# A change to a kernel

A Trainium2 kernel in raw Bass. Each change is traced through the code before it is run; then its result is given, and at the end why.

## The inputs

From the reference program:

~~~python
D_MODEL = 1024
BATCH = 1
SEQ = 1024
DEPTH = 1
HEAD_DIM = 64
ATTN_GROUPS = ((128, 1), (512, 4), (2048, 16))
HEADS_PER_GROUP = 4
N_ATTN_HEADS = HEADS_PER_GROUP * len(ATTN_GROUPS)
ATTN_WIDTH = N_ATTN_HEADS * HEAD_DIM
ATTN_OUT_WIDTH = HEADS_PER_GROUP * HEAD_DIM
LRU_WIDTH = D_MODEL
LRU_BLOCKS = 16
LRU_BLOCK_WIDTH = LRU_WIDTH // LRU_BLOCKS
LRU_C = 8.0
CONV_WIDTH = 4
N_EXPERTS = 16
CAPACITY_FACTOR = 2
EXPERT_FF = 2 * D_MODEL
ROPE_THETA = 10000.0
NORM_EPS = 1e-6
NEG_INF = -1e30
IN_WIDTH = 3 * ATTN_WIDTH + 2 * LRU_WIDTH + 2 * D_MODEL
IN_SPLITS = (ATTN_WIDTH, 2 * ATTN_WIDTH, 3 * ATTN_WIDTH, 3 * ATTN_WIDTH + LRU_WIDTH,
             3 * ATTN_WIDTH + 2 * LRU_WIDTH, 3 * ATTN_WIDTH + 2 * LRU_WIDTH + D_MODEL)
kernel_name = 'hybrid_dilated_attn_rglru_ec_moe_block'
~~~

The reference program's inputs, by name, type and shape:

~~~text
x: float32 [1, 1024, 1024]
c: float32 [1, 1024]
positions: int32 [1, 1024]
w_ada: float32 [1, 1024, 6144]
b_ada: float32 [1, 6144]
norm1_w: float32 [1, 1024]
w_in: float32 [1, 1024, 6400]
q_norm_w: float32 [1, 12, 64]
k_norm_w: float32 [1, 12, 64]
conv_w: float32 [1, 4, 1, 1024]
conv_b: float32 [1, 1024]
lru_w_a: float32 [1, 2, 16, 64, 64]
lru_b_a: float32 [1, 2, 1024]
lru_w_x: float32 [1, 2, 16, 64, 64]
lru_b_x: float32 [1, 2, 1024]
lru_lambda: float32 [1, 2, 1024]
w_attn_branch: float32 [1, 256, 1024]
w_lru_branch: float32 [1, 1024, 1024]
w_out: float32 [1, 1024, 1024]
norm2_w: float32 [1, 1024]
w_router: float32 [1, 1024, 16]
w_gate: float32 [1, 16, 1024, 2048]
w_up: float32 [1, 16, 1024, 2048]
w_down: float32 [1, 16, 2048, 1024]
~~~

## The kernel

This version passes the check below. Parts that the changes do not touch are left out, as marked.

~~~python
from contextlib import ExitStack
import numpy as np
import concourse.bass as bass
from concourse import mybir
P = 128
F32 = mybir.dt.float32
F32R = mybir.dt.float32r
I32 = mybir.dt.int32
U32 = mybir.dt.uint32
ALU = mybir.AluOpType
ACT = mybir.ActivationFunctionType
AX = mybir.AxisListType
D = 1024
T = 1024
KC = D // P
TT = T // P
HALF = 512
HD = 64
GROUPS = 3
ROWS = 32
SLOTS = 4
AW = GROUPS * SLOTS * HD
QK_CHUNKS = AW // P
# ... lines 24 to 27 left out
NEG = -1e30
UNIT = 256
RAW = 3
IN_Q, IN_K, IN_V = 0, AW, 2 * AW
IN_XR = 3 * AW
# ... lines 33 to 41 stand in the diff
C_EPS = C_ONE + 1
# ... lines 43 to 51 stand in the diff
A_END = A_BADA + 48
B_CW, B_CB, B_BA, B_BX, B_LAM = 0, 32, 40, 56, 72
B_END = 88
def constants():
    c = np.zeros((P, C_END), np.float32)
    p = np.arange(P)
    c[:, C_ID:C_ID + P] = np.eye(P)
    c[:, C_ONE] = 1.0
# ... lines 60 to 71 stand in the diff
    c[:, C_PI2] = np.pi / 2
    return c
def fetch_plan():
    plan = [("ada", u, "dve") for u in range(8)]
    ada = lambda u: ("ada", u, "dve")
    plan += [("qk", 0, "dve"), ada(8)]
# ... lines 78 to 86 left out
class Build:
    def __init__(self, nc, ctx, dram):
        self.nc, self.ctx, self.dram = nc, ctx, dram
# ... lines 90 to 95 left out
        for kind, n, reader in self.plan:
            group = "ada" if kind == "ada" else "split" if kind in split_kinds else "pe"
# ... lines 98 to 118 left out
        self.raw = place.rearrange("p (s n) -> p s n", s=RAW)
        self.hi = self.sb("hi_ring", [P, 2, D], F32R, ctx)
        self.lo = self.sb("lo_ring", [P, 2, D], F32R, ctx)
    def sb(self, name, shape, dt=F32, ctx=None):
        return (ctx or self.ctx).enter_context(self.nc.sbuf_tensor(name, shape, dt))
    def ps(self, name, shape, ctx):
        return ctx.enter_context(self.nc.psum_tensor(name, shape, F32))
    def sem(self, name):
        return self.ctx.enter_context(self.nc.semaphore(name))
# ... lines 128 to 130 left out
        rows = lambda w: w.rearrange("(c p) n -> p c n", p=P)
# ... lines 132 to 183 left out
        raw = self.unit(kind, n)
# ... lines 185 to 234 left out
        self.eng, self.sem, self.n = eng, sem, 0
# ... lines 236 to 254 left out
        ins = b.nc.vector.scalar_tensor_tensor(out=a, in0=w[:, c, :], scalar=cact[:, c:c + 1], in1=a,
                                               op0=ALU.mult, op1=ALU.add)
# ... lines 257 to 262 left out
        last = b.nc.tensor.matmul(ps_mod[:, 2 * u + i:2 * u + i + 1], acc[:, u % 2, i * P:(i + 1) * P],
                                  ones_col, start=True, stop=True)
    last.then_inc(acc_free, 1)
def stage_norm(b, g):
    nc, d = b.nc, b.dram
    with ExitStack() as ctx:
# ... lines 269 to 287 left out
        const, par_a, par_b, mod, cact, acc = g.const, g.par_a, g.par_b, g.mod, g.cact, g.acc
# ... lines 289 to 350 left out
        def _(dve):
# ... lines 352 to 367 left out
            nc.vector.scalar_tensor_tensor(out=mod[:, 8:16], in0=mod[:, 8:16], scalar=1.0, in1=par_a[:, A_N1:A_N1 + 8],
                                           op0=ALU.add, op1=ALU.mult).then_inc(mod_ready, 1)
            dve.wait_ge(mod_ready, 1)
            def modulate(c):
# ... lines 372 to 375 left out
                nc.vector.tensor_scalar(h32[:, j % 4, :], ps_x[:, j % 4, :], mod[:, 8 + c:9 + c],
                                        mod[:, c:c + 1], ALU.mult, ALU.add).then_inc(h32_dve, 1)
# ... lines 378 to 385 left out
        def _(pe):
            pe.wait_ge(const_in, 16)
            pe.wait_ge(c_in, 16)
            nc.tensor.transpose(ps_par[:, 2 * P:2 * P + KC], rows_a[A_C:A_C + KC, :],
                                const[0:KC, C_ID:C_ID + KC]).then_inc(c_ps, 1)
# ... lines 391 to 395 left out
            nc.tensor.transpose(ps_par[:, P:P + B_END], rows_b[:, :],
                                const[0:B_END, C_ID:C_ID + B_END]).then_inc(par_ps, 1)
# ... lines 398 to 409 left out
def stage_qkv(b, g):
# ... lines 411 to 413 left out
    n_spread = 2 * n_qk
    vv_steps = [(r, m, t) for r in range(2) for m in ((0, 1, 2, 3) if r == 0 else (2, 3, 4, 5)) for t in range(4)]
    vv_last = (3, 5)
    with ExitStack() as ctx:
        pos_in, folded, trig = b.sem("pos_in"), b.sem("folded"), b.sem("trig")
        sq_ready, sum_done, swap_in = b.sem("sq_ready"), b.sem("head_sums"), b.sem("swap_in")
        rot_read, rotated = b.sem("rot_read"), b.sem("qk_rotated")
        std_ready, inverted, rstd_hi, rstd_lo = b.sem("qk_std"), b.sem("qk_rstd"), b.sem("rstd_hi"), b.sem("rstd_lo")
        spread_ps, normalised = b.sem("spread_ps"), b.sem("qk_normalised")
        v_ps, v_read, link, mod_ready = b.sem("v_ps"), b.sem("v_read"), b.sem("qkv_link"), b.sem("mod_ready")
        rot = b.sb("rotated", [P, T], ctx=ctx)
# ... lines 425 to 431 stand in the diff
        pos = g.attn_t[:, 0, :].bitcast(I32)
        ps_a = b.ps("ps_proj", [P, 4, HALF], ctx)
        ps_s = b.ps("ps_headsums", [P, 2, HALF], ctx)
        ps_r = b.ps("ps_spread", [P, HALF], ctx)
        ps_mod = b.ps("ps_mod1", [P, HALF], ctx)
        const, par_a, mod, cact, acc = g.const, g.par_a, g.mod, g.cact, g.acc
        proj_out = lambda j: ps_a[:, 2 * (j % 2):2 * (j % 2) + 2, :].rearrange("p a n -> p (a n)")
        spread = [ps_r[:, :], ps_s[:, 0, :], ps_s[:, 1, :]]
        lag = 6
        vv_item = lambda m: b.items[("vv", m // 2)] + m % 2
# ... lines 442 to 447 stand in the diff
        def _(sp):
            sp.dma_start(pos[:, :], d["positions"].to_broadcast([P, T])).then_inc(pos_in, 16)
            b.fetch_until(sp, "vv", 1)
            b.fetch_until(sp, "ada", 23)
        @block.scalar
        def _(act):
            for at in (0, ROWS):
                nc.scalar.activation(head_rows[at:at + ROWS, :, :],
                                     const[at:at + ROWS, C_ID + at:C_ID + at + n_heads].unsqueeze(2).to_broadcast(
                                         [ROWS, n_heads, HD]), ACT.Copy).then_inc(rstd_hi, 1)
            act.wait_ge(folded, 1)
            nc.scalar.activation(sin[:, :], angle[:, :], ACT.Sin, scale=const[:, C_SIGN:C_SIGN + 1]).then_inc(trig, 1)
            nc.scalar.activation(cos[:, :], angle[:, :], ACT.Abs).then_inc(trig, 1)
            act.wait_ge(trig, 2)
            nc.scalar.activation(cos[:, :], cos[:, :], ACT.Sin, scale=-1.0,
                                 bias=const[:, C_PI2:C_PI2 + 1]).then_inc(trig, 1)
            for j in range(n_qk):
# ... lines 465 to 467 left out
                if j >= 2:
                    act.wait_ge(rotated, j - 1)
                w = (A_QN if j < QK_CHUNKS else A_KN) + j % QK_CHUNKS
                nc.scalar.activation(square[:, :], proj_out(j), ACT.Square).then_inc(sq_ready, 1)
                nc.scalar.activation(raw_qk[:, j % 2, :], proj_out(j), ACT.Identity,
                                     scale=par_a[:, w:w + 1]).then_inc(sq_ready, 1)
# ... lines 474 to 480 left out
                for n in range(4):
                    dst, src = slice(32 * n, 32 * n + 32), slice(32 * (n ^ 1), 32 * (n ^ 1) + 32)
                    act.dma_start(swapped[dst, :], raw_qk[src, j % 2, :]).then_inc(swap_in, 16)
            act.wait_ge(rotated, n_qk)
            act.wait_ge(sum_done, n_qk)
# ... lines 486 to 492 stand in the diff
                    act.wait_ge(inverted, 1)
                    nc.scalar.activation(r_split[0:ROWS, :], rstd[:, :], ACT.Copy).then_inc(rstd_hi, 1)
            for i in range(2):
                b.split_high(act, "vv", 0, i)
# ... lines 497 to 508 stand in the diff
            chain = Chain(dve, link)
            two_pi = 2 * np.pi
            c1 = 6.28125
            c2 = float(np.round((two_pi - c1) * 2 ** 21) / 2 ** 21)
# ... lines 513 to 526 left out
            def rotate(j):
                raw = raw_qk[:, j % 2, :]
                if j:
                    dve.wait_ge(rotated, j)
                dve.wait_ge(swap_in, 64 * (j + 1))
# ... lines 532 to 538 stand in the diff
                ada_unit(b, dve, chain, 8 + j, acc, g.acc_free, cact)
                if j + 2 < n_qk:
                    b.split_low(dve, "qk", (j + 2) // 2, j % 2)
# ... lines 542 to 545 left out
            nc.vector.reciprocal(rstd[:, :], rstd[:, :]).then_inc(inverted, 1)
            dve.wait_ge(rstd_hi, 3)
            nc.vector.tensor_tensor(r_split[ROWS:2 * ROWS, :], rstd[:, :], r_split[0:ROWS, :].bitcast(F32), ALU.subtract).then_inc(rstd_lo, 1)
            dve.wait_ge(rotated, n_qk)
# ... lines 550 to 565 stand in the diff
                    b.split_low(dve, "vv", 2, m - 2)
                if (r, m, t) in ((0, 0, 1), (0, 2, 1), (1, 4, 2)):
                    ada_unit(b, dve, chain, {0: 21, 2: 22, 4: 23}[m], acc, g.acc_free, cact)
            dve.wait_ge(g.acc_free, 24)
            chain(nc.vector.tensor_tensor(mod[:, 16:48], ps_mod[:, 16:48], par_a[:, A_BADA + 16:A_BADA + 48],
                                          ALU.add))
            nc.vector.scalar_tensor_tensor(out=mod[:, 32:40], in0=mod[:, 32:40], scalar=1.0,
                                           in1=par_a[:, A_N2:A_N2 + 8], op0=ALU.add,
                                           op1=ALU.mult).then_inc(mod_ready, 1)
        @block.tensor
        def _(pe):
            def head_sums(j):
                pe.wait_ge(sq_ready, 2 * j + 1)
                at = C_SEL + ROWS - 2 - 2 * j
# ... lines 580 to 591 left out
            def spread_one(m):
                j, h = divmod(m, 2)
                if m == 0:
                    pe.wait_ge(rstd_lo, 1)
                if m >= 3:
                    pe.wait_ge(normalised, m - 2)
                two = head_rows[:, 2 * j:2 * j + 2, :].rearrange("p h n -> p (h n)")
# ... lines 599 to 616 stand in the diff
            ada_sum(b, pe, 20, acc, g.acc_free, ps_mod, const[:, C_ONE:C_ONE + 1])
            for k, (r, m, t) in enumerate(vv_steps):
                if t == 0:
# ... lines 620 to 632 stand in the diff
                                                stop=(final and c == 1 and x == 2))
# ... lines 634 to 796 stand in the diff
        names = ["gate_in", "wg_hi", "wg_lo", "zeroed", "conv_done", "xc_hi", "xc_lo", "gates_f", "gates_b",
                 "tanh_f", "tanh_b", "a2_f", "a2_b", "z_f", "z_b", "ix_f", "ix_b", "sqrt_f", "sqrt_b", "u_f", "u_b",
                 "scan_f", "lru_done", "gelu_done", "lam_exp", "decay"]
        sem = {n: b.sem("lru_" + n) for n in names}
# ... lines 801 to 806 left out
        small = b.sb("small", [P, 4, 16], ctx=ctx)
# ... lines 808 to 812 left out
        col = lambda at: par[:, at:at + 1]
# ... lines 814 to 817 left out
        def _(sp):
            b.fetch_until(sp, "xy", KC - 1)
        @block.gpsimd
        def _(pool):
            nc.gpsimd.memset(wg[:, :, :], 0.0).then_inc(sem["zeroed"], 1)
            pool.wait_ge(sem["zeroed"], 1)
            for j in range(KC):
                if j:
                    pool.wait_ge(sem["wg_lo"], j)
                for w, name in enumerate(("lru_w_a", "lru_w_x")):
                    for h in range(2):
                        dst = wg[HD * h:HD * (h + 1), w::2, HD * h:HD * (h + 1)]
                        src = d[name][0, :, 2 * j + h].rearrange("w k n -> k w n")
                        pool.dma_start(dst, src).then_inc(sem["gate_in"], 16)
        @block.scalar
        def _(act):
            link = Chain(act, link_act)
            def gate_weights(j):
# ... lines 836 to 838 left out
                nc.scalar.activation(wg_hi[:, :, :], wg[:, :, :], ACT.Copy).then_inc(sem["wg_hi"], 1)
            def conv_high(j):
# ... lines 841 to 843 left out
                nc.scalar.activation(xc_hi[:, :], xc[:, j % 2, :], ACT.Copy).then_inc(sem["xc_hi"], 1)
# ... lines 845 to 847 left out
            def direction(j, way, gates, tanh, z_done, u_done, last_read, a2_done):
# ... lines 849 to 852 left out
                nc.scalar.activation(recur[:, way, :], flat(ps_ga), ACT.Tanh, scale=0.5,
                                     bias=half_bias[:, k:k + 1]).then_inc(sem[tanh], 1)
# ... lines 855 to 1019 left out
        steps = [(o, h) for o in range(2) for h in range(2)]
# ... lines 1021 to 1147 left out
        sem = {n: b.sem("out_" + n) for n in names}
# ... lines 1149 to 1151 left out
        spare = g.lru_t
        rows = lambda r: spare[:, r, :] if r < 2 else g.attn_t[:, 0, :]
# ... lines 1154 to 1157 left out
        stat = b.sb("out_stat", [P, 2, 3], ctx=ctx)
# ... lines 1159 to 1161 left out
        const, mod = g.const, g.mod
        logits_flat = logits[:, :, :, :].rearrange("p a b e -> p (a b e)")
        by_tile = logits[:, :, :, :].rearrange("p a b e -> p (a b) e")
        ident = const[:, C_ID:C_ID + P]
# ... lines 1166 to 1369 left out
TILES = [("gate", 0), ("up", 0), ("gate", 1), ("up", 1), ("gate", 2), ("up", 2), ("down", 0),
         ("gate", 3), ("up", 3), ("down", 1), ("down", 2), ("down", 3)]
NT = len(TILES)
QUARTER = FF // 4
# ... lines 1374 to 1391 left out
        src = w.rearrange("(q c p) n -> q p c n", q=4, p=P)[q]
    else:
        src = w.rearrange("(c p) (q n) -> q p c n", p=P, q=4)[q]
    dst = raw_tile(g, t).rearrange("p (c n) -> p c n", n=D if kind == "down" else QUARTER)
# ... lines 1396 to 1398 left out
def stage_experts(b, g, out, h2_dram):
    nc, d = b.nc, b.dram
    with ExitStack() as ctx:
# ... lines 1402 to 1419 left out
        ident = g.const[:, C_ID:C_ID + P]
# ... lines 1421 to 1424 left out
        at = {name: t for t, name in enumerate(TILES)}
# ... lines 1426 to 1526 left out
        def _(pe):
# ... lines 1528 to 1544 left out
            def expert(e, last=False):
                pe.wait_ge(turn_lo, e * 5 + 1)
                for t, (kind, q) in enumerate(TILES):
# ... lines 1548 to 1551 left out
                    for i in range(2):
# ... lines 1553 to 1559 left out
                        else:
                            bank = gate_bank(q) if kind == "gate" else up_bank(q)
                            for c in range(4 * i, 4 * i + 4):
                                ins = product(bank, x_hi[:, c, :], x_lo[:, c, :], t, c,
                                              slice(c * QUARTER, (c + 1) * QUARTER), c == 0, c == KC - 1)
                    ins.then_inc(tile_done, 1)
# ... lines 1566 to 1585 left out
def program(nc, dram, out, debug=None):
    with ExitStack() as ctx:
        b = Build(nc, ctx, dram)
        g = Shared()
        g.const = b.sb("const", [P, C_END])
        g.par_a, g.par_b = b.sb("par_a", [P, A_END]), b.sb("par_b", [P, B_END])
        g.mod, g.cact, g.acc = b.sb("mod", [P, 48]), b.sb("silu_c", [P, KC]), b.sb("acc", [P, 2, UNIT])
        g.acc_free = b.sem("acc_free")
        g.slot_gate, g.slot_token = b.sb("slot_gate", [P, E]), b.sb("slot_token", [P, E], U32)
        g.tiles = b.sb("tiles", [P, EARLY_TILES, TILE])
# ... lines 1596 to 1598 left out
        g.area = flat_tiles[:, ring_end:]
        g.h_hi, g.h_lo = b.sb("h_hi", [P, KC, T], F32R), b.sb("h_lo", [P, KC, T], F32R)
        g.hi_ready, g.lo_ready = b.sem("moe_hi_ready"), b.sem("moe_lo_ready")
        with ExitStack() as mixer:
            b.rings(mixer, flat_tiles[:, 0:ring_end])
            g.attn_t = b.sb("attn_t", [P, 2, T], ctx=mixer)
            stage_norm(b, g)
            with ExitStack() as qkv:
# ... lines 1607 to 1615 stand in the diff
            with ExitStack() as banks:
                g.ps_proj = b.ps("ps_projected", [P, 4, HALF], banks)
                stage_lru(b, g)
                g.merged = g.area[:, 0:KC * T].rearrange("p (c n) -> p c n", n=T)
# ... lines 1620 to 1639 left out
~~~

## The check

Each version is built for the chip and then run in the instruction-level simulator with its race detector on. The run must end, and the outputs must be finite and agree with the reference within bounds. A version can fail by a data race, a semaphore race, a deadlock, NaN or inf, wrong values, a read of memory that it has not written, or a refusal by the build. The simulator fills memory that was never written with NaN and refuses most reads of bytes that still belong to an earlier tile. The race detector takes semaphore waits and drains, with what follows from them, as order. Queue order serves between TensorE's matmuls and transposes, except in the row-tile case below; on another engine it does not order a compute instruction's write after an earlier compute instruction's read, whatever the distance. It also counts as data races, when nothing orders them, two engines on one PSUM bank and 32-partition quadrant, reads included; two matmuls from different row tiles of one tiling mode into one bank and quadrant; and two Pool instructions in which different Q7 cores both read or both write the same 16 partitions, the cores being counted from each operand's start partition. A wait on an engine's compute instruction covers its earlier compute instructions. Most reads of SBUF or PSUM bytes last written under another tensor's name are refused, padding included.

## Change 1, to the kernel above

~~~diff
--- before.py
+++ after.py
@@ -33,9 +33,9 @@
 IN_YR = IN_XR + D
 IN_GA = IN_YR + D
 IN_GL = IN_GA + D
-G0_KEYS, G12_KEYS = 640, 256
-KEYS = G0_KEYS + 2 * G12_KEYS
-M0_PAD = P + 3
+WINDOW = 2 * P
+KEYS = WINDOW + 2 * P + P
+V0_TILES = TT + 1
 CONV = 4
 C_ID = 0
 C_ONE = C_ID + P
@@ -43,9 +43,13 @@
 C_SEL = C_EPS + 1
 C_SIGN = C_SEL + 2 * ROWS - 2
 C_M0 = C_SIGN + 1
-C_M1 = C_M0 + G0_KEYS + M0_PAD + 1
-C_M2 = C_M1 + G12_KEYS + P
-C_FREQ = C_M2 + G12_KEYS
+C_M1 = C_M0 + WINDOW
+C_M2 = C_M1 + 2 * 2 * P
+C_TO0 = C_M2 + P
+C_TO12 = C_TO0 + P
+C_ROW12 = C_TO12 + P
+C_ROW0 = C_ROW12 + TT
+C_FREQ = C_ROW0 + TT
 C_PI2 = C_FREQ + 1
 C_END = C_PI2 + 1
 A_C, A_N1, A_N2, A_QN, A_KN, A_BADA = 0, 8, 16, 24, 30, 36
@@ -60,12 +64,20 @@
     c[:, C_SEL + ROWS - 2:C_SEL + ROWS] = (p[:, None] // HD == np.arange(2)[None, :]) / HD
     half = HD // 2
     c[:, C_SIGN] = np.where(p % HD < half, -1.0, 1.0)
-    y = np.arange(G0_KEYS + M0_PAD + 1)
-    c[:, C_M0:C_M1] = np.where(np.abs(y[None] - M0_PAD - 4 * p[:, None]) <= 64, 0.0, NEG)
-    y = np.arange(G12_KEYS + P)
-    c[:, C_M1:C_M2] = np.where(np.abs(y[None] - P - p[:, None]) <= 64, 0.0, NEG)
-    y = np.arange(G12_KEYS)
-    c[:, C_M2:C_FREQ] = np.where((y[None] - p[:, None]) % 4 == 0, 0.0, NEG)
+    far = -NEG
+    y = np.arange(WINDOW)
+    c[:, C_M0:C_M1] = np.where(np.abs(y[None] - HD - p[:, None]) <= 64, 0.0, far)
+    rank = lambda u: 2 * p + u
+    keys = np.concatenate([rank(0), rank(1)])
+    for u in range(2):
+        c[:, C_M1 + u * WINDOW:C_M1 + (u + 1) * WINDOW] = np.where(np.abs(keys[None] - rank(u)[:, None]) <= 64, 0.0, far)
+    c[:, C_M2:C_TO0] = np.where(p[None] % 2 == p[:, None] % 2, 0.0, far)
+    meet = p[:, None] % 16 == p[None] // 8
+    c[:, C_TO0:C_TO12] = meet
+    c[:, C_TO12:C_ROW12] = meet.T
+    c[:, C_ROW12:C_ROW0] = p[:, None] // 16 == np.arange(TT)[None]
+    tile = np.arange(TT)[None]
+    c[:, C_ROW0:C_FREQ] = (p[:, None] % 4 == tile // 2) & (p[:, None] // 4 % 2 == tile % 2)
     inv = np.float32(10000.0) ** (-np.arange(half, dtype=np.float32) / np.float32(half))
     c[:, C_FREQ] = inv[p % half]
     c[:, C_EPS] = EPS
@@ -425,7 +437,7 @@
         rstd = rot[0:ROWS, :]
         r_split = b.sb("rstd_split", [2 * ROWS, T], F32R, ctx)
         head_rows = b.sb("head_rows", [2 * ROWS, n_heads, HD], F32R, ctx)
-        spare = g.v[:, :].rearrange("p (s n) -> p s n", n=T)
+        spare = g.v[:, 0:6 * T].rearrange("p (s n) -> p s n", n=T)
         cos, sin, square, turns, raw_qk = (spare[:, 0, :], spare[:, 1, :], spare[:, 2, :], spare[:, 3, :],
                                            spare[:, 4:6, :])
         angle, swapped = rot, turns
@@ -442,6 +454,8 @@
         vv_chunk = lambda m: 2 * (m % 4)
         item = lambda j: b.items[("qk", j // 2)] + j % 2
         place = g.qk
+        stored = lambda j: place(j) if j % QK_CHUNKS < 2 else place(j).rearrange("p (c u a) -> p a u c", c=4, u=2)
+        natural = lambda j, ap: ap if j % QK_CHUNKS < 2 else ap.rearrange("p (a u c) -> p a u c", u=2, c=4)
         halves = [slice(0, HALF), slice(HALF, T)]
         block = ctx.enter_context(nc.Block())
         @block.sync
@@ -486,7 +500,7 @@
             nc.scalar.activation(rstd[:, :], ps_s[0:ROWS, :, :].rearrange("p a n -> p (a n)"), ACT.Sqrt,
                                  bias=const[0:ROWS, C_EPS:C_EPS + 1]).then_inc(std_ready, 1)
             act.wait_ge(rotated, n_qk)
-            for t in range(TT):
+            for t in range(V0_TILES):
                 act.wait_ge(v_ps, t + 1)
                 nc.scalar.activation(g.v0[:, t, :], ps_a[:, t % 4, 0:UNIT], ACT.Copy).then_inc(v_read, 1)
                 if t == lag - 4:
@@ -497,12 +511,12 @@
             for i in range(2):
                 b.split_high(act, "vv", 1, i)
             for t in range(4):
-                act.wait_ge(v_ps, TT + t + 1)
+                act.wait_ge(v_ps, V0_TILES + t + 1)
                 nc.scalar.activation(g.v12[:, t, :], ps_a[:, t, :], ACT.Copy).then_inc(v_read, 1)
             for i in range(2):
                 b.split_high(act, "vv", 2, i)
             for t in range(4):
-                act.wait_ge(v_ps, TT + 4 + t + 1)
+                act.wait_ge(v_ps, V0_TILES + 4 + t + 1)
                 nc.scalar.activation(g.v12[:, 4 + t, :], ps_a[:, t, :], ACT.Copy).then_inc(v_read, 1)
         @block.vector
         def _(dve):
@@ -532,7 +546,7 @@
                 nc.vector.tensor_tensor(rot[:, :], swapped[:, :], sin[:, :], ALU.mult).then_inc(rot_read, 1)
                 chain(nc.vector.tensor_tensor(raw, raw, cos[:, :], ALU.mult))
                 dve.wait_ge(rot_read, j + 1)
-                nc.vector.tensor_tensor(place(j), rot[:, :], raw, ALU.add).then_inc(rotated, 1)
+                nc.vector.tensor_tensor(stored(j), natural(j, rot[:, :]), natural(j, raw), ALU.add).then_inc(rotated, 1)
             for j in range(n_qk):
                 if j >= 1:
                     rotate(j - 1)
@@ -550,16 +564,19 @@
             def normalise(m):
                 j, h = divmod(m, 2)
                 dve.wait_ge(spread_ps, m + 1)
-                qk = place(j)[:, halves[h]]
-                nc.vector.tensor_tensor(qk, qk, spread[m % 3], ALU.mult).then_inc(normalised, 1)
-            for m in range(TT - lag):
+                qk, by = place(j)[:, halves[h]], spread[m % 3]
+                if j % QK_CHUNKS >= 2:
+                    qk = place(j).rearrange("p (c u a) -> p c u a", c=4, u=2)[:, :, :, HD * h:HD * h + HD]
+                    by = by.rearrange("p (a u c) -> p c u a", u=2, c=4)
+                nc.vector.tensor_tensor(qk, qk, by, ALU.mult).then_inc(normalised, 1)
+            for m in range(V0_TILES - lag):
                 normalise(m)
             ada_unit(b, dve, chain, 20, acc, g.acc_free, cact)
             for i in range(2):
                 b.split_low(dve, "vv", 0, i)
             for k, (r, m, t) in enumerate(vv_steps):
-                if TT - lag + k < n_spread:
-                    normalise(TT - lag + k)
+                if V0_TILES - lag + k < n_spread:
+                    normalise(V0_TILES - lag + k)
                 if (r, m, t) in ((0, 0, 3), (0, 1, 3)):
                     b.split_low(dve, "vv", 1, m)
                 if (r, m, t) in ((1, 2, 3), (1, 3, 3)):
@@ -599,18 +616,18 @@
                 nc.tensor.matmul(spread[m % 3], two, r_split[:, halves[h]], start=True, stop=True).then_inc(spread_ps, 1)
             k = b.items[("v", 0)]
             pe.wait_ge(b.split_ready, k + 2)
-            for t in range(TT):
+            for t in range(V0_TILES):
                 if t >= 4:
                     pe.wait_ge(v_read, t - 3)
                 for c in range(KC):
-                    tok = lambda h: h[:, c, t * P:(t + 1) * P]
+                    tok = lambda h: h[:, c, min(max(t * P - HD, 0), T - P):][:, 0:P]
                     w = lambda ring: b.shaped(ring, "v", (k + c // 4) % 2)[:, c % 4, :]
                     for m, (a, r) in enumerate(((g.h_hi, b.hi), (g.h_lo, b.hi), (g.h_hi, b.lo))):
                         last = nc.tensor.matmul(ps_a[:, t % 4, 0:UNIT], tok(a), w(r),
                                                 start=(c == 0 and m == 0), stop=(c == KC - 1 and m == 2))
                 last.then_inc(v_ps, 1)
-                if t == TT - 1:
-                    pe.wait_ge(v_ps, TT)
+                if t == V0_TILES - 1:
+                    pe.wait_ge(v_ps, V0_TILES)
                     pe.sem_inc(b.pair_done, 2)
                 if t >= lag:
                     spread_one(t - lag)
@@ -620,13 +637,13 @@
                     pe.wait_ge(b.split_ready, vv_item(m) + 1)
                 first, final = m == (0, 2)[r], m == vv_last[r]
                 if first:
-                    pe.wait_ge(v_read, TT - 3 + 4 * r + t)
+                    pe.wait_ge(v_read, V0_TILES + t + 1 if r else V0_TILES if t == 0 else V0_TILES - 4 + t)
                 tile = 4 * r + t
                 for c in range(2):
                     chunk = vv_chunk(m) + c
                     def tok(h):
-                        by_class = h[:, chunk, :].rearrange("p (j r) -> p r j", r=4)
-                        return by_class[:, tile // 2, (tile % 2) * P:(tile % 2 + 1) * P]
+                        by_class = h[:, chunk, :].rearrange("p (a u c) -> p c u a", u=2, c=4)
+                        return by_class[:, tile // 2, tile % 2, :]
                     w = lambda ring: b.shaped(ring, "vv", vv_item(m) % 2)[:, c, :]
                     for x, (a, y) in enumerate(((g.h_hi, b.hi), (g.h_lo, b.hi), (g.h_hi, b.lo))):
                         last = nc.tensor.matmul(ps_a[:, t, :], tok(a), w(y), start=(first and c == 0 and x == 0),
@@ -634,163 +651,288 @@
                 if final:
                     last.then_inc(v_ps, 1)
                     if t == 3 and r == 1:
-                        pe.wait_ge(v_ps, TT + 4 * r + 4)
+                        pe.wait_ge(v_ps, V0_TILES + 4 * r + 4)
                         pe.sem_inc(b.pair_done, 1)
                 elif t == 3 and (r, m) not in ((0, 2), (0, 3)):
                     last.then_inc(b.pair_done, 1)
-                if TT - lag + k < n_spread:
-                    spread_one(TT - lag + k)
+                if V0_TILES - lag + k < n_spread:
+                    spread_one(V0_TILES - lag + k)
                 if (r, m, t) in ((0, 1, 1), (0, 3, 1), (1, 5, 1)):
                     ada_sum(b, pe, {1: 21, 3: 22, 5: 23}[m], acc, g.acc_free, ps_mod, const[:, C_ONE:C_ONE + 1])
 def stage_attention(b, g):
     nc = b.nc
-    units = [(c, i, s) for c in range(4) for i in range(2) for s in range(SLOTS)]
-    n_units = len(units)
+    steps = [(h, m) for h in range(2) for m in range(TT)]
+    n_units = 2 * len(steps)
+    SCORED, JOIN_AT = 3, TT + 1
     with ExitStack() as ctx:
-        s_ps, s_read, max_ready, p_ready = b.sem("s_ps"), b.sem("s_read"), b.sem("max_ready"), b.sem("p_ready")
+        s_ps, s_read = b.sem("s_ps"), b.sem("s_read")
+        max0, max12, p_ready = b.sem("max0_ready"), b.sem("max12_ready"), b.sem("p_ready")
         t_ps, t_read_act, t_read_dve = b.sem("t_ps"), b.sem("t_read_act"), b.sem("t_read_dve")
         pv_done, o_read, link = b.sem("pv_done"), b.sem("o_read"), b.sem("attn_link")
-        prob = b.sb("prob", [P, 2, KEYS], ctx=ctx)
-        prob_t = b.sb("prob_t", [P, KEYS], ctx=ctx)
-        stat = b.sb("stat", [P, 4, 6], ctx=ctx)
-        attn = g.acc
+        fed, made, gap_ready, gap_exp = b.sem("join_fed"), b.sem("join_made"), b.sem("join_gap"), b.sem("join_exp")
+        laid, added = b.sem("join_laid"), b.sem("join_added")
+        prob = b.sb("prob", [P, SCORED, KEYS], ctx=ctx)
+        prob_t = b.sb("prob_t", [P, 2, KEYS], ctx=ctx)
+        own0 = b.sb("own0", [P, 2, 2, 2, TT], ctx=ctx)
+        own12 = b.sb("own12", [P, 2, 2, 2, TT], ctx=ctx)
+        least = b.sb("least", [P, 2], ctx=ctx)
+        small = b.sb("join_small", [P, 8, 32], ctx=ctx)
+        wide = g.acc
         ps_s = b.ps("ps_s", [P, 3, HALF], ctx)
-        ps_t = b.ps("ps_t", [P, 3, HALF], ctx)
+        ps_t = b.ps("ps_t", [P, 2, HALF], ctx)
         ps_o = b.ps("ps_o", [P, 2, HALF], ctx)
+        ps_e = b.ps("ps_join", [P, HALF], ctx)
         const = g.const
-        flat_s = ps_s[:, :, :].rearrange("p a n -> p (a n)")
         flat_t = ps_t[:, :, :].rearrange("p a n -> p (a n)")
         ident = const[:, C_ID:C_ID + P]
+        to0, to12 = const[:, C_TO0:C_TO12], const[:, C_TO12:C_ROW12]
+        row12, row0 = const[:, C_ROW12:C_ROW0], const[:, C_ROW0:C_FREQ]
         block = ctx.enter_context(nc.Block())
-        def classes(ap):
-            return ap.rearrange("p (j r) -> p r j", r=4)
-        def heads(first, group, s):
-            base = HD * (s % 2)
-            return g.qk(first + 2 * group + s // 2)[base:base + HD, :]
+        def window(m):
+            first, end = max(0, P * m - HD), min(T, P * m + P + HD)
+            at = first - (P * m - HD)
+            return at, at + end - first, first, end
+        def blocks0(m):
+            return [(HD, P, 0, HD) if m == 0 else (0, P, 0, P), (HD, WINDOW - HD, HD, P) if m == TT - 1 else (P, WINDOW, 0, P)]
+        out0, out12 = (lambda h: g.qk(h)), (lambda h: g.qk(2 + h))
         @block.tensor
         def _(pe):
-            def scores(u):
-                c, i, s = units[u]
-                if u:
-                    pe.wait_ge(s_read, u)
-                for group in range(GROUPS):
-                    q = classes(heads(0, group, s))[:, c, i * P:(i + 1) * P]
-                    k = heads(QK_CHUNKS, group, s)
-                    if group == 0:
-                        at = 384 * i
-                        parts = [(0, k[:, at:at + HALF]), (HALF, k[:, at + HALF:at + G0_KEYS])]
-                    else:
-                        parts = [((G0_KEYS, 2 * HALF)[group - 1], classes(k)[:, c, :])]
-                    for col, keys in parts:
-                        last = nc.tensor.matmul(flat_s[:, col:col + keys.shape[1]], q, keys, start=True, stop=True)
-                last.then_inc(s_ps, 1)
+            def scores(k):
+                h, m = steps[k]
+                tile, keys1 = slice(m * P, (m + 1) * P), slice(m // 2 * WINDOW, (m // 2 + 1) * WINDOW)
+                at, end, first, last_key = window(m)
+                if k:
+                    pe.wait_ge(s_read, 2 * k)
+                def score(s, group, out, keys):
+                    rows = slice(HD * s, HD * (s + 1))
+                    return nc.tensor.matmul(out, g.qk(2 * group + h)[rows, tile], g.qk(QK_CHUNKS + 2 * group + h)[rows, keys],
+                                            start=True, stop=True)
+                score(0, 2, ps_s[:, 2, 0:P], tile).then_inc(s_ps, 1)
+                score(1, 0, ps_s[:, 1, at:end], slice(first, last_key))
+                score(0, 0, ps_s[:, 0, at:end], slice(first, last_key))
+                score(1, 1, ps_s[:, 1, WINDOW:HALF], keys1)
+                score(0, 1, ps_s[:, 0, WINDOW:HALF], keys1).then_inc(s_ps, 1)
+                pe.wait_ge(s_ps, 3 * k + 1)
+                score(1, 2, ps_s[:, 2, P:2 * P], tile).then_inc(s_ps, 1)
             def transpose(u):
+                h, m = steps[u // 2]
                 pe.wait_ge(p_ready, u + 1)
                 if u:
                     pe.wait_ge(t_read_act, u)
                     pe.wait_ge(t_read_dve, u)
-                if u >= 5 and u % 4 == 1:
-                    attn_out(u // 4 - 1)
-                for n in range(KEYS // P):
-                    last = nc.tensor.transpose(flat_t[:, n * P:(n + 1) * P], prob[:, u % 2, n * P:(n + 1) * P], ident)
+                for n, (a, z, _, _) in enumerate(blocks0(m)):
+                    nc.tensor.transpose(ps_t[0:z - a, 0, n * P:(n + 1) * P], prob[:, u % SCORED, a:z], ident)
+                for n in range(2, 5):
+                    last = nc.tensor.transpose(flat_t[:, n * P:(n + 1) * P], prob[:, u % SCORED, n * P:(n + 1) * P], ident)
                 last.then_inc(t_ps, 1)
-            def attn_out(tile):
-                pe.wait_ge(o_read, SLOTS * (tile + 1))
-                for ch in range(2):
-                    last = nc.tensor.transpose(ps_t[:, 2, (1 + ch) * P:(2 + ch) * P],
-                                               attn[:, tile % 2, ch * P:(ch + 1) * P], ident)
-                return last
             def values(u):
-                c, i, s = units[u]
+                h, m = steps[u // 2]
+                head = slice((2 * h + u % 2) * HD, (2 * h + u % 2 + 1) * HD)
                 pe.wait_ge(t_read_act, u + 1)
                 pe.wait_ge(t_read_dve, u + 1)
                 if u >= 2:
                     pe.wait_ge(o_read, u - 1)
-                head = slice(s * HD, (s + 1) * HD)
-                tiles = [g.v0[:, 3 * i + n, head] for n in range(5)]
-                for group in range(2):
-                    tiles += [g.v12[:, 2 * c + n, group * UNIT + s * HD:group * UNIT + (s + 1) * HD] for n in range(2)]
-                for n, v in enumerate(tiles):
-                    last = nc.tensor.matmul(ps_o[:, u % 2, 0:HD], prob_t[:, n * P:(n + 1) * P], v,
-                                            start=(n == 0), stop=(n == len(tiles) - 1))
+                for n, (_, _, first, end) in enumerate(blocks0(m)):
+                    nc.tensor.matmul(ps_o[:, u % 2, 0:HD], prob_t[first:end, u % 2, n * P:(n + 1) * P],
+                                     g.v0[first:end, m + n, head], start=(n == 0), stop=(n == 1))
+                keys = [g.v12[:, 2 * (m // 2), head], g.v12[:, 2 * (m // 2) + 1, head], g.v12[:, m, UNIT:][:, head]]
+                for n, v in enumerate(keys):
+                    last = nc.tensor.matmul(ps_o[:, u % 2, HD:2 * HD], prob_t[:, u % 2, (2 + n) * P:(3 + n) * P], v,
+                                            start=(n == 0), stop=(n == 2))
                 last.then_inc(pv_done, 1)
-            for step in range(n_units + 2):
-                if step < n_units:
-                    scores(step)
-                if 1 <= step <= n_units:
-                    transpose(step - 1)
-                if step >= 2:
-                    values(step - 2)
-            pe.wait_ge(t_read_dve, n_units)
-            attn_out(7).then_inc(t_ps, 1)
+            def join_out(h):
+                pe.wait_ge(fed, 4 * h + 1)
+                if h:
+                    pe.wait_ge(added, 2 * h)
+                nc.tensor.matmul(ps_e[:, 0:WINDOW], to0, wide[:, 0, :], start=True, stop=True).then_inc(made, 1)
+            def join_back(h):
+                pe.wait_ge(fed, 4 * h + 2)
+                nc.tensor.matmul(ps_e[:, WINDOW:WINDOW + P], to12, wide[:, 0, 0:P], start=True, stop=True).then_inc(made, 1)
+            def join_turn(h, n):
+                pe.wait_ge(fed, 4 * h + 3 + n // 2)
+                if n:
+                    pe.wait_ge(laid, 2 * h + min(n, 2))
+                if n > 2:
+                    pe.wait_ge(added, 2 * h + 1)
+                src = (out0, out12)[n // 2](h)
+                for i in range(4):
+                    tile = slice((4 * (n % 2) + i) * P, (4 * (n % 2) + i + 1) * P)
+                    last = nc.tensor.transpose(ps_e[:, i * P:(i + 1) * P], src[:, tile], ident)
+                last.then_inc(made, 1)
+            parts = [lambda: join_out(0), lambda: join_back(0)] + [lambda n=n: join_turn(0, n) for n in range(4)]
+            for k in range(len(steps) + 1):
+                if k < len(steps):
+                    scores(k)
+                if k:
+                    transpose(2 * k - 2)
+                    if k >= 2:
+                        values(2 * k - 3)
+                    transpose(2 * k - 1)
+                    values(2 * k - 2)
+                if 0 <= k - JOIN_AT - 1 < len(parts):
+                    parts[k - JOIN_AT - 1]()
+            values(n_units - 1)
+            join_out(1)
+            join_back(1)
+            for n in range(4):
+                join_turn(1, n)
         @block.scalar
         def _(act):
+            def softmax(u):
+                h, m = steps[u // 2]
+                at, end, _, _ = window(m)
+                p = prob[:, u % SCORED, :]
+                act.wait_ge(max0, u + 1)
+                nc.scalar.activation(p[:, at:end], p[:, at:end], ACT.Exp, scale=-1.0, bias=own0[:, h, 0, u % 2, m:m + 1],
+                                     accum_out=own0[:, h, 1, u % 2, m:m + 1])
+                act.wait_ge(max12, u + 1)
+                nc.scalar.activation(p[:, WINDOW:KEYS], p[:, WINDOW:KEYS], ACT.Exp, scale=-1.0,
+                                     bias=own12[:, h, 0, u % 2, m:m + 1],
+                                     accum_out=own12[:, h, 1, u % 2, m:m + 1]).then_inc(p_ready, 1)
             def evacuate(u):
                 act.wait_ge(t_ps, u + 1)
-                if u:
-                    act.wait_ge(pv_done, u)
-                nc.scalar.activation(prob_t[:, 0:HALF], ps_t[:, 0, :], ACT.Copy).then_inc(t_read_act, 1)
+                if u >= 2:
+                    act.wait_ge(pv_done, u - 1)
+                nc.scalar.activation(prob_t[:, u % 2, 0:HALF], ps_t[:, 0, :], ACT.Copy).then_inc(t_read_act, 1)
+            def join_gap(h):
+                act.wait_ge(gap_ready, h + 1)
+                nc.scalar.activation(small[:, 2, :], small[:, 2, :], ACT.Exp).then_inc(gap_exp, 1)
+            def join_lay(h, n):
+                act.wait_ge(made, 6 * h + 3 + n)
+                nc.scalar.activation(g.attn_t[:, h, n * HALF:(n + 1) * HALF], ps_e[:, :], ACT.Copy).then_inc(laid, 1)
             for i in range(2):
                 b.split_high(act, "xy", 0, i)
+            parts = [lambda: None, lambda: join_gap(0), lambda: None, lambda: join_lay(0, 0), lambda: join_lay(0, 1)]
             for u in range(n_units):
-                act.wait_ge(max_ready, u + 1)
-                nc.scalar.activation(prob[:, u % 2, :], prob[:, u % 2, :], ACT.Exp, bias=stat[:, u % 4, 3:4],
-                                     accum_out=stat[:, u % 4, 4:5]).then_inc(p_ready, 1)
+                softmax(u)
                 if u:
                     evacuate(u - 1)
+                if u % 2 and 0 <= u // 2 - JOIN_AT - 1 < len(parts):
+                    parts[u // 2 - JOIN_AT - 1]()
             evacuate(n_units - 1)
+            join_gap(1)
+            join_lay(1, 0)
+            join_lay(1, 1)
         @block.vector
         def _(dve):
             chain = Chain(dve, link)
             def maximum(u):
-                c, i, s = units[u]
-                st = stat[:, u % 4, :]
-                if u >= 2:
-                    dve.wait_ge(t_ps, u - 1)
-                dve.wait_ge(s_ps, u + 1)
-                m0, m1 = C_M0 + M0_PAD - c - P * i, C_M1 + P - P * i
-                parts = [(0, 0, G0_KEYS, m0), (G0_KEYS, G0_KEYS, G12_KEYS, m1),
-                         (G0_KEYS + G12_KEYS, 2 * HALF, G12_KEYS, C_M2)]
-                for n, (dst, src, width, mask) in enumerate(parts):
-                    ins = nc.vector.tensor_tensor_reduce(
-                        out=prob[:, u % 2, dst:dst + width], in0=flat_s[:, src:src + width],
-                        in1=const[:, mask:mask + width], scale=HD ** -0.5,
-                        scalar=st[:, n - 1:n] if n else -3e38, op0=ALU.add, op1=ALU.max,
-                        accum_out=st[:, n:n + 1])
-                    if n < 2:
-                        chain(ins)
-                ins.then_inc(s_read, 1)
-                dve.wait_ge(s_read, u + 1)
-                nc.vector.tensor_scalar(st[:, 3:4], st[:, 2:3], -1.0, None, ALU.mult).then_inc(max_ready, 1)
-            def attn_evacuate(tile):
-                c, i = divmod(tile, 2)
-                out = g.attn_t[:, :, :].rearrange("p a (j r) -> p a r j", r=4)[:, :, c, i * P:(i + 1) * P]
-                return nc.vector.tensor_copy(out, ps_t[:, 2, P:3 * P].rearrange("p (a n) -> p a n", a=2))
+                h, m = steps[u // 2]
+                at, end, _, _ = window(m)
+                p, s = prob[:, u % SCORED, :], u % 2
+                dve.wait_ge(s_ps, 3 * (u // 2) + 3)
+                if u >= SCORED:
+                    dve.wait_ge(t_ps, u - SCORED + 1)
+                def least_of(dst, src, mask, start, into):
+                    return nc.vector.tensor_tensor_reduce(out=dst, in0=src, in1=mask, scale=-HD ** -0.5, scalar=start,
+                                                          op0=ALU.add, op1=ALU.min, accum_out=into)
+                least_of(p[:, at:end], ps_s[:, s, at:end], const[:, C_M0 + at:C_M0 + end], 3e38,
+                         own0[:, h, 0, s, m:m + 1]).then_inc(max0, 1)
+                mask = C_M1 + m % 2 * WINDOW
+                chain(least_of(p[:, WINDOW:HALF], ps_s[:, s, WINDOW:HALF], const[:, mask:mask + WINDOW], 3e38,
+                               least[:, s:s + 1]))
+                least_of(p[:, HALF:KEYS], ps_s[:, 2, s * P:(s + 1) * P], const[:, C_M2:C_TO0], least[:, s:s + 1],
+                         own12[:, h, 0, s, m:m + 1]).then_inc(max12, 1)
+                dve.wait_ge(max12, u + 1)
+                dve.sem_inc(s_read, 1)
             def evacuate(u):
                 dve.wait_ge(t_ps, u + 1)
-                if u:
-                    dve.wait_ge(pv_done, u)
-                if u >= 5 and u % 4 == 1:
-                    attn_evacuate(u // 4 - 1)
-                nc.vector.tensor_copy(prob_t[:, HALF:KEYS], flat_t[:, HALF:KEYS]).then_inc(t_read_dve, 1)
-            def normalise(u):
-                tile, s = divmod(u, SLOTS)
-                st = stat[:, u % 4, :]
+                if u >= 2:
+                    dve.wait_ge(pv_done, u - 1)
+                nc.vector.tensor_copy(prob_t[:, u % 2, HALF:KEYS], flat_t[:, HALF:KEYS]).then_inc(t_read_dve, 1)
+            def keep(u):
+                h, m = steps[u // 2]
                 dve.wait_ge(pv_done, u + 1)
-                chain(nc.vector.reciprocal(st[:, 5:6], st[:, 4:5]))
-                nc.vector.tensor_scalar(attn[:, tile % 2, s * HD:(s + 1) * HD], ps_o[:, u % 2, 0:HD],
-                                        st[:, 5:6], None, ALU.mult).then_inc(o_read, 1)
+                both = g.area[:, 0:4 * T].rearrange("p (n t) -> p n t", t=T)[:, h::2, :]
+                at = m * P + u % 2 * HD
+                nc.vector.tensor_copy(both[:, :, at:at + HD], ps_o[:, u % 2, 0:2 * HD].rearrange("p (n d) -> p n d", n=2)
+                                      ).then_inc(o_read, 1)
+            by_tile = lambda ap: ap.rearrange("p (t r) -> p t r", t=TT)
+            there, top, gaps, dens, total, scale, scale12 = (small[:, n, :] for n in range(7))
+            two = lambda ap: ap.rearrange("p (q r) -> p q r", q=2)
+            def join_out(h):
+                dve.wait_ge(p_ready, 16 * (h + 1))
+                mine = own12[:, h, :, :, :].rearrange("p q s t -> p (q s t)")
+                chain(nc.vector.tensor_tensor(by_tile(wide[:, 0, :]), mine.unsqueeze(1).to_broadcast([P, TT, 32]),
+                                              row12.unsqueeze(2).to_broadcast([P, TT, 32]), ALU.mult))
+                dve.sem_inc(fed, 1)
+            def join_gap(h):
+                dve.wait_ge(made, 6 * h + 1)
+                picked = wide[:, 1, :].rearrange("p (r t) -> p r t", t=TT)
+                chain(nc.vector.tensor_tensor(picked, ps_e[:, 0:WINDOW].rearrange("p (r t) -> p r t", t=TT),
+                                              row0.unsqueeze(1).to_broadcast([P, 32, TT]), ALU.mult))
+                chain(nc.vector.tensor_reduce(there, picked, AX.X, ALU.add))
+                mine = own0[:, h, 0, :, :].rearrange("p s t -> p (s t)")
+                other = there.rearrange("p (t q s) -> p q s t", t=TT, q=2)[:, 0, :, :]
+                of = lambda ap: ap.rearrange("p (s t) -> p s t", s=2)
+                chain(nc.vector.tensor_tensor(of(top[:, 0:16]), of(mine), other, ALU.min))
+                chain(nc.vector.tensor_tensor(gaps[:, 0:16], top[:, 0:16], mine, ALU.subtract))
+                chain(nc.vector.tensor_tensor(of(gaps[:, 16:32]), of(top[:, 0:16]), other, ALU.subtract))
+                dve.sem_inc(gap_ready, 1)
+            def join_back(h):
+                dve.wait_ge(gap_exp, h + 1)
+                of = lambda ap: ap.rearrange("p (s t) -> p s t", s=2)
+                other = there.rearrange("p (t q s) -> p q s t", t=TT, q=2)[:, 1, :, :]
+                mine = own0[:, h, 1, :, :]
+                chain(nc.vector.tensor_tensor(of(dens[:, 0:16]), of(gaps[:, 0:16]), mine, ALU.mult))
+                chain(nc.vector.tensor_tensor(of(dens[:, 16:32]), of(gaps[:, 16:32]), other, ALU.mult))
+                chain(nc.vector.tensor_tensor(total[:, 0:16], dens[:, 0:16], dens[:, 16:32], ALU.add))
+                chain(nc.vector.reciprocal(total[:, 16:32], total[:, 0:16]))
+                chain(nc.vector.tensor_tensor(two(scale), two(gaps), total[:, 16:32].unsqueeze(1).to_broadcast([P, 2, 16]),
+                                              ALU.mult))
+                chain(nc.vector.tensor_tensor(wide[:, 0, 0:P].rearrange("p (r t) -> p r t", t=TT),
+                                              scale[:, 16:32].unsqueeze(2).to_broadcast([P, 16, TT]),
+                                              row0.unsqueeze(1).to_broadcast([P, 16, TT]), ALU.mult))
+                dve.sem_inc(fed, 1)
+            def scale_tiles(out, by):
+                o = out.rearrange("p (t s d) -> p t s d", s=2, d=HD)
+                by = by.rearrange("p (s t) -> p t s", s=2).unsqueeze(3).to_broadcast([P, TT, 2, HD])
+                chain(nc.vector.tensor_tensor(o, o, by, ALU.mult))
+                dve.sem_inc(fed, 1)
+            def join_scale(h):
+                dve.wait_ge(o_read, 16 * (h + 1))
+                scale_tiles(out0(h), scale[:, 0:16])
+                dve.wait_ge(made, 6 * h + 2)
+                picked = wide[:, 0, P:2 * P].rearrange("p (s m t) -> p s m t", s=2, m=TT)
+                for s in range(2):
+                    theirs = ps_e[:, WINDOW + s * HD:WINDOW + (s + 1) * HD].rearrange("p (t m) -> p m t", m=TT)
+                    chain(nc.vector.tensor_tensor(picked[:, s, :, :], theirs, row12.unsqueeze(1).to_broadcast([P, TT, TT]),
+                                                  ALU.mult))
+                chain(nc.vector.tensor_reduce(scale12[:, 0:16], wide[:, 0, P:2 * P].rearrange("p (r t) -> p r t", t=TT),
+                                              AX.X, ALU.add))
+                scale_tiles(out12(h), scale12[:, 0:16])
+            def join_add(h, n):
+                dve.wait_ge(made, 6 * h + 5 + n)
+                dve.wait_ge(laid, 2 * h + 2)
+                at = g.attn_t[:, h, :].rearrange("p (a u c) -> p c u a", u=2, c=4)[:, 2 * n:2 * n + 2, :, :]
+                nc.vector.tensor_tensor(at, at, ps_e[:, :].rearrange("p (c u a) -> p c u a", c=2, u=2), ALU.add).then_inc(added, 1)
             for i in range(2):
                 b.split_low(dve, "xy", 0, i)
-            for step in range(n_units + 2):
-                if step < n_units:
-                    maximum(step)
-                if 1 <= step <= n_units:
-                    evacuate(step - 1)
-                if step >= 2:
-                    normalise(step - 2)
-            dve.wait_ge(t_ps, n_units + 1)
-            attn_evacuate(7).then_inc(t_read_dve, 1)
+            parts = [lambda: join_gap(0), lambda: join_back(0), lambda: join_scale(0), lambda: None, lambda: None,
+                     lambda: join_add(0, 0), lambda: join_add(0, 1)]
+            for k in range(len(steps) + 1):
+                if k < len(steps):
+                    maximum(2 * k)
+                if k:
+                    evacuate(2 * k - 2)
+                if k < len(steps):
+                    maximum(2 * k + 1)
+                if k:
+                    if k >= 2:
+                        keep(2 * k - 3)
+                    evacuate(2 * k - 1)
+                    keep(2 * k - 2)
+                if k == JOIN_AT:
+                    join_out(0)
+                if 0 <= k - JOIN_AT - 1 < len(parts):
+                    parts[k - JOIN_AT - 1]()
+            keep(n_units - 1)
+            join_out(1)
+            join_gap(1)
+            join_back(1)
+            join_scale(1)
+            for n in range(2):
+                join_add(1, n)
 def stage_lru(b, g):
     nc, d = b.nc, b.dram
     with ExitStack() as ctx:
@@ -1607,9 +1749,9 @@
                 in_area = (EARLY_TILES * TILE - ring_end) // T
                 k_rest = b.sb("k_rest", [P, 2 * QK_CHUNKS - in_area, T], ctx=qkv)
                 g.qk = lambda n: g.area[:, n * T:(n + 1) * T] if n < in_area else k_rest[:, n - in_area, :]
-                g.v = b.sb("v", [P, GROUPS * TT * UNIT], ctx=qkv)
-                g.v0 = g.v[:, 0:TT * UNIT].rearrange("p (t n) -> p t n", n=UNIT)
-                g.v12 = g.v[:, TT * UNIT:].rearrange("p (t n) -> p t n", n=2 * UNIT)
+                g.v = b.sb("v", [P, (V0_TILES + 2 * TT) * UNIT], ctx=qkv)
+                g.v0 = g.v[:, 0:V0_TILES * UNIT].rearrange("p (t n) -> p t n", n=UNIT)
+                g.v12 = g.v[:, V0_TILES * UNIT:].rearrange("p (t n) -> p t n", n=2 * UNIT)
                 stage_qkv(b, g)
                 stage_attention(b, g)
             g.lru_t = b.sb("lru_t", [P, KC, T], ctx=mixer)
~~~

### Trace

1. Hunks in order.
- Constants: `WINDOW=256`, `KEYS=640`, `V0_TILES=9`; new masks and selectors C_M0..C_ROW0 in `const`.
- `spare`: first 6T columns of `g.v`.
- `stored`/`natural`: q/k of groups 1 and 2 stored permuted; `normalise` follows.
- V loop: nine v0 tiles shifted by 64 tokens; `v_ps`, `v_read` waits shifted; v12 in the order (c u a).
- `stage_attention` rewritten: PSUM `ps_s` 3, `ps_t` 2, `ps_o` 2, `ps_e` 1 banks; sems `max0`, `max12`, `fed`, `made`, `gap_*`, `laid`, `added`; SBUF `prob` of 3 slots, `prob_t` of 2, `own0`, `own12`, `least`, `small`; `wide = g.acc`.
- `g.v` grows to 25*256 columns.

2. Space. The mask and selector part of `const` was 772+384+256=1412 columns and is 256+512+128+128+128+8+8=1168, so 976 bytes fewer. `g.v` goes from 6144 to 6400 columns, 1024 bytes more. The attention tensors go from 2304+1152+24=3480 to 1920+1280+64+64+2+256=3586 columns, 424 bytes more. Growth is small, and the total cannot be formed from the printed lines. PSUM is 3+2+2+1=8 banks, exactly full.

3. Permuted q/k. Token = 8a+4u+c. `stored(j)` and `natural(j, ...)` both have shape (128, 2, 4). In `normalise`, half h holds 512 tokens, that is a in 64h..64h+63, and `by` rearranged (a u c) → c u a has the same 4×2×64 shape. Column tile m is c=m//2, u=m%2, and v12's `tok` uses `tile // 2, tile % 2`. Class rank is 2a+u, agreeing with `rank(u)`. Group 2 needs equal token mod 16, so equal parity of a inside one tile, which is the C_M2 mask. Consistent.

4. V waits. Do the vv banks get reused early? v0 tile 8 lands in bank 0, tiles 5, 6, 7 in banks 1, 2, 3. For r=0, t=0 waits `v_read` 9; t=1 waits 6 (tile 5 read); t=3 waits 8 (tile 7). For r=1, t waits 9+t+1, the read of vv tile t. ACT waits `V0_TILES + t + 1` and `V0_TILES + 4 + t + 1`, matching the PE's increments. The spread covers 3 + 32 steps ≥ 24. Closed.

5. Scores and row tiles. Head 0 sits on rows 0-63, head 1 on rows 64-127. Bank 0 takes head 0 only, bank 1 head 1 only. Bank 2 takes head 0, then `pe.wait_ge(s_ps, 3 * k + 1)`, then head 1; the count 3k+1 is reached by head 0's bank-2 matmul. Reuse at step k waits `s_read` 2k. `dve.sem_inc(s_read, 1)` follows a wait on `max12`, whose instruction covers the earlier DVE reads. Closed.

6. Deadlock? `scores(k)` needs `maximum(2k-1)`, which needs `t_ps` 2k-3, from `transpose(2k-4)`, issued in PE step k-1 ahead of `scores(k)`. `transpose(1)` needs `t_read` 1 from `evacuate(0)`; ACT issues that after `softmax(1)`, which needs only DVE's `maximum(1)`, and DVE's own `evacuate(0)` stands before that and needs only `transpose(0)`. `values(u)` for u≥2 needs `o_read` u-1 from `keep(u-2)`: for u=2, `keep(0)` is at DVE step 1. No cycle in the printed loop.

7. Window edges, m=7. `window(7)` is (0, 192, 832, 1024). Block 1 is (64, 192, 64, 128): 128 written columns, keys 896..1023, giving 128 output partitions. `values` uses partitions 64-127, keys 960..1023, and v0 tile 8 is clamped to start at 896, so its partitions 64-127 are the same keys. Correct, and all of that output region is written.

8. Window edges, m=0. `window(0)` is (64, 256, 0, 192). Block 0 is `(HD, P, 0, HD)`: a=64, z=128. The transpose is `nc.tensor.transpose(ps_t[0:z - a, 0, n * P:(n + 1) * P], prob[:, u % SCORED, a:z], ident)`, so the output is `ps_t[0:64, 0, 0:128]`. Block 1 (128, 256) fills `ps_t[:, 0, 128:256]`, and n=2..4 fill columns 256..639 of `flat_t`. `ps_t[64:128, 0, 0:128]` is written by nothing at u=0.

9. Who reads that region? `values` uses only `prob_t[0:64, ...]` for block 0, so the arithmetic is right: v0 tile 0 partitions 0-63 are keys 0..63. The evacuation is not so narrow: `nc.scalar.activation(prob_t[:, u % 2, 0:HALF], ps_t[:, 0, :], ACT.Copy)` reads all 128 partitions and all 512 columns. At u=0 this includes partitions 64-127, columns 0-127.

10. Can those bytes count as written under the name `ps_t`? u=0 is the first transpose into it, and h=0, m=0 is the first step. Could the transpose fill the untouched partitions? Its 64 output partitions cover quadrants 0 and 1 exactly; the PSUM page of the Trainium skill confines a write's effects to the quadrants the output touches, and data outside the output stays. No memset of `ps_t` appears. The bank was held in the previous stage by a tensor of another name (`ps_proj`, `ps_headsums`, `ps_spread` or `ps_mod1`, whose four allocations also filled eight banks), or was never written. Either way the copy reads foreign or unwritten bytes, and that read is refused. By u=16 (h=1, m=0) the region holds data of earlier units; the fault is at u=0 (and again u=1, as `ps_t` is shared and m is still 0).

11. Remaining places, briefly. `prob[:, ..., 0:64]` at m=0 is never read, since the exponent uses `at:end`. In `values`, u=14 (rows 64-127) and u=16 (rows 0-63) share a bank, ordered by `o_read` 15. `keep` overwrites `g.qk(h)` and `g.qk(2+h)` tile m only after `pv_done`, later than both heads' scores of that tile. The join's `wide` is filled through `row12` in all 256 columns before `join_out` on PE reads it. The places in `values`, `keep` and the join come after the failing read.

12. Weighing. Nothing in the qkv changes fails on the printed lines. The first attention unit contains a read that is certain on every schedule: ACT's first `evacuate(0)` of bank 0 of `ps_t`, over 64 partitions × 128 columns that no transpose has filled. The forecast is a refused read of memory not written under this tensor's name.

Verdict before the run: it reads memory that it has not written, or goes out of bounds (chance of passing: 6 in 100).

### Result

The version read memory that it had not written, or went out of bounds.

~~~text
RuntimeError: Attempt to read data for psum tensor ps_t (id: 9) accessed memory that's potentially conflicting with
  - ps_proj (line 137, 
~~~

## Trying a fix

Steps 8 to 10 found it: `ps_t` in the message is the tensor `evacuate` copies whole; the last owner named is `ps_proj` (line 137; text cut). The repair narrows that copy. Two join faults behind it, an early `fed` wait and late ACT `parts`, are mended too.

~~~diff
--- before.py
+++ after.py
@@ -750,5 +750,5 @@
                 nc.tensor.matmul(ps_e[:, WINDOW:WINDOW + P], to12, wide[:, 0, 0:P], start=True, stop=True).then_inc(made, 1)
             def join_turn(h, n):
-                pe.wait_ge(fed, 4 * h + 3 + n // 2)
+                pe.wait_ge(fed, 4 * h + 4)
                 if n:
                     pe.wait_ge(laid, 2 * h + min(n, 2))
@@ -794,5 +794,8 @@
                 if u >= 2:
                     act.wait_ge(pv_done, u - 1)
-                nc.scalar.activation(prob_t[:, u % 2, 0:HALF], ps_t[:, 0, :], ACT.Copy).then_inc(t_read_act, 1)
+                at = P if steps[u // 2][1] == 0 else 0
+                if at:
+                    nc.scalar.activation(prob_t[0:HD, u % 2, 0:at], ps_t[0:HD, 0, 0:at], ACT.Copy)
+                nc.scalar.activation(prob_t[:, u % 2, at:HALF], ps_t[:, 0, at:HALF], ACT.Copy).then_inc(t_read_act, 1)
             def join_gap(h):
                 act.wait_ge(gap_ready, h + 1)
@@ -803,5 +806,5 @@
             for i in range(2):
                 b.split_high(act, "xy", 0, i)
-            parts = [lambda: None, lambda: join_gap(0), lambda: None, lambda: join_lay(0, 0), lambda: join_lay(0, 1)]
+            parts = [lambda: join_gap(0), lambda: None, lambda: join_lay(0, 0), lambda: join_lay(0, 1)]
             for u in range(n_units):
                 softmax(u)
~~~

At m=0 the copy now takes only written regions, and its last instruction still signals `t_read_act`. `fed` 4h+4 keeps `join_turn` from overwriting `ps_e` before `theirs` is read. Before, PE's `join_back(0)` at k=11 waited through ACT's `join_gap(0)` for `transpose(22)` at k=12, a cycle; one place earlier needs only `transpose(20)`. The lays move likewise. No space is added. Another hidden race or wrong value in the large rewrite remains the risk. Chance of passing: 72 in 100.

The patched version gave wrong values.

~~~text
output 0 (1, 1024, 1024): relative error 3.977e-01 (under 2e-2 is asked for); farthest at (0, 664, 584): -33.582542419433594 for 256.968017578125
~~~

### A second try, on top of the first

The refused read is gone and the run ends without a race or deadlock; a fault it hid now shows. Output 0 has relative error 3.977e-01, farthest at (0, 664, 584). `least_of` passes `scale=-HD ** -0.5`, `op0=ALU.add`, `op1=ALU.min`, with `far = -NEG`, or +1e30, in the masks. If the scale multiplies the sum, as the finite wrong values suggest, a masked score becomes about -1.25e29. `ALU.min` picks it, `Exp` with `scale=-1.0` gives masked keys 1 and allowed keys 0. The old kernel's positive scale kept its mask negative in either order. The line at fault is `far = -NEG`: the mask must be negative before a negative scale. `far` feeds `C_M0`, `C_M1` and `C_M2`, so one line mends all three. The join's index maps and the permuted layouts agree on recount.

~~~diff
--- before.py
+++ after.py
@@ -65,5 +65,5 @@
     half = HD // 2
     c[:, C_SIGN] = np.where(p % HD < half, -1.0, 1.0)
-    far = -NEG
+    far = NEG
     y = np.arange(WINDOW)
     c[:, C_M0:C_M1] = np.where(np.abs(y[None] - HD - p[:, None]) <= 64, 0.0, far)
~~~

With -1e30 in the mask, the sum times -1/8 is +1.25e29, so the minimum comes from allowed keys and `Exp` turns masked ones into zero. Allowed entries still add 0.0. Waits, tiles and space stay as in the run that ended. The risk is the order of scale and addition inside `tensor_tensor_reduce`, inferred from the result: were the scale applied first, this sign would be wrong and another cause would stand. Chance of passing: 83 in 100.

The patched version passed the check.

The passing run bears out the sign and so the scale-after-sum order that try 2 inferred; the patched version was not run on a chip. The patch cures the faults; at m = 0 ACT now issues two copies where it issued one. Try 1's "copies whole" is wrong: ACT's `evacuate` copies bank 0 of `ps_t`. The `fed` and `parts` edits rest on recount, since no run tested either alone; `fed` 4h+4 also orders `join_turn(h, 0)` and `join_turn(h, 1)` after the rest of `join_scale`, though only the reads of `theirs` have to come first.

## Why change 1 failed

First fault: a copy may read only bytes written under its own tensor's name. The rule comes from the check and the message. Before the change each transpose had 128 output partitions, so each evacuated column was filled on all of them.

By the code a chip would not be harmed by this read: `values` takes `prob_t[first:end, ...]`, rows 0-63 for that block, so the stale rows never reach a result (chip: not run).

Second fault: an additive mask must keep its sense through whatever follows it. `tensor_tensor_reduce` scales the sum, so under a negative scale and `ALU.min` the mask has to be negative before scaling. The passing run, whose one new edit is `far = NEG`, bears this out. Before the change a positive scale and `ALU.max` went with `NEG`. This is arithmetic, not a checker's rule.

The join held two more. The third `fed` of each h came before DVE read `theirs`, so `join_turn(h, 0)` could overwrite `ps_e`: a signal that frees a bank must follow its last read. And an ACT part behind `evacuate(u - 1)` must not feed a PE part that stands before that unit's transpose.

The trace in hindsight. The forecast was right for the first fault, and by the true cause: steps 8 to 10 decided it.

Step 6 is false where it says "DVE's own `evacuate(0)` stands before that", meaning before `maximum(1)`. DVE issues `maximum(0)` and `maximum(1)` at k=0, then `maximum(2)`, and only then `evacuate(0)` at k=1. `maximum(2)` needs `s_ps` 6 from `scores(1)`, which PE issues before `transpose(0)`, so no cycle follows there.

Step 6 is also false where it ends "No cycle in the printed loop", for it left out the join parts inside that loop. Besides the cycle that try 1 names, PE's `join_turn(0, 1)` at k=13 waited for `laid` 1 from `join_lay(0, 0)` at u=27, behind `evacuate(26)`, whose `transpose(26)` PE issues at k=14. The first run stopped before either. The patched version moves ACT's parts one place earlier.

Step 3 checks which keys the masks allow and never their sign; no step follows `far` through the negative scale. That fault changed the outputs once the run could end.

Step 11 checked the join only for `wide`, and so missed the read of `theirs` after the third `fed`.

The result settles step 10's doubt whether earlier contents count as written under `ps_t`: they do not.

To carry over. When a change narrows a transpose's output at an edge tile, compare its partitions with those of every later copy of that PSUM bank on the first trip, even where the final consumer slices the extra rows away. When a change turns a maximum into a minimum by a negative scale, follow one masked entry through the operation before flipping the mask's sign.
